# A change to a kernel

A Trainium2 kernel in raw Bass. Each change is traced through the code before it is run; then its result is given, and at the end why.

## The inputs

From the reference program:

~~~python
D_MODEL = 1024
BATCH = 1
SEQ = 1024
DEPTH = 1
DEC_BATCH = 8
DEC_SEQ = 1
PAST_LEN = 8192
PAGE_SIZE = 128
N_META = 16
EPS = 1e-6
GDN_HEADS = 4
GDN_DK = 128
GDN_DV = 128
GDN_CHUNK = 64
CONV_W = 4
GDN_QK_W = GDN_HEADS * GDN_DK
GDN_V_W = GDN_HEADS * GDN_DV
CONV_CH = 2 * GDN_QK_W + GDN_V_W
DA_HEADS = 4
DA_DQK = 64
DA_DV = 2 * DA_DQK
DA_QK_W = DA_HEADS * 2 * DA_DQK
DA_V_W = DA_HEADS * DA_DV
ROPE_DIM = DA_DQK // 4
ROPE_THETA = 500000.0
Q_BLOCK = 128
MIX_W = GDN_V_W + DA_V_W
PROJ_W = CONV_CH + GDN_V_W + 2 * GDN_HEADS + 2 * DA_QK_W + DA_V_W
N_GROUPS = 4
EXPERTS_PER_GROUP = 8
N_EXPERTS = N_GROUPS * EXPERTS_PER_GROUP
TOP_K = 2
D_EXPERT = 256
kernel_name = 'hymba_gdn_diffattn_hmoe_step'
~~~

The reference program's inputs, by name, type and shape:

~~~text
x_prompt: float32 [1, 1024, 1024]
x_sample: float32 [8, 1, 1024]
cache_k: float32 [1, 640, 128, 4, 128]
cache_v: float32 [1, 640, 128, 4, 128]
state_conv: float32 [1, 8, 3, 1536]
state_gdn: float32 [1, 8, 4, 128, 128]
page_table: int32 [8, 64]
meta_tokens: float32 [16, 1024]
w_norm_mix: float32 [1, 1024]
w_in: float32 [1, 1024, 3592]
w_conv: float32 [1, 4, 1536]
a_log: float32 [1, 4]
dt_bias: float32 [1, 4]
w_gnorm: float32 [1, 128]
lambda_q1: float32 [1, 64]
lambda_k1: float32 [1, 64]
lambda_q2: float32 [1, 64]
lambda_k2: float32 [1, 64]
w_subln: float32 [1, 128]
w_out: float32 [1, 1024, 1024]
w_norm_ffn: float32 [1, 1024]
w_group: float32 [1, 1024, 4]
w_expert: float32 [1, 1024, 32]
w_gate: float32 [1, 32, 1024, 256]
w_up: float32 [1, 32, 1024, 256]
w_down: float32 [1, 32, 256, 1024]
w_final: float32 [1024]
~~~

## The kernel

This version passes the check below. Parts that the changes do not touch are left out, as marked.

~~~python
import math
from contextlib import ExitStack, contextmanager
from dataclasses import dataclass
import numpy as np
import concourse.bass as bass
from concourse import mybir
F32 = mybir.dt.float32
I32 = mybir.dt.int32
BF16 = mybir.dt.bfloat16
U32 = mybir.dt.uint32
ALU = mybir.AluOpType
ACT = mybir.ActivationFunctionType
AX_X = mybir.AxisListType.X
P = 128
# ... lines 15 to 23 left out
H = 4
# ... lines 25 to 40 left out
G, EPG, NE, FE = 4, 8, 32, 256
# ... lines 42 to 60 left out
class Chain:
    def __init__(self, eng, sem, per):
        self.eng, self.sem, self.per, self.base, self.n = eng, sem, per, 0, 0
    def begin(self, t):
        self.base, self.n = t * self.per, 0
    def done(self, ins):
        self.n += 1
        ins.then_inc(self.sem, 1)
    def sync(self):
        self.eng.wait_ge(self.sem, self.base + self.n)
    def link(self, ins):
        self.done(ins)
        self.sync()
    def end(self):
        assert self.n == self.per, f"{self.sem}: {self.n} steps, {self.per} declared"
RSQRT_STEPS = 12
def rsqrt(nc, ch, y, x, tmp, scale, bias, times=1.0):
# ... lines 78 to 82 left out
        last = times if step == 2 else 1.0
# ... lines 84 to 86 left out
def bc(ap, *shape):
    return ap.to_broadcast(list(shape))
# ... lines 89 to 92 left out
LAST = TILES - 1
UNITS = [(0, LAST), (1, LAST)] + [(n, t) for n in range(2) for t in range(LAST)] + [(n, t) for n in range(2, len(COLS)) for t in (LAST, *range(LAST))]
TILE_ORDER = (LAST, *range(LAST))
# ... lines 96 to 103 left out
PLACES = {"pd_vals": 0, "pd_w": 8192, "pd_vn": 12352, "pd_o": 13376, "pd_keys": 13888, "pd_q": 22080, "pd_xT": 26176, "pd_w_in": 35392,
          "pd_out": 43584, "pd_x": 45632, "pd_xn": 47680, "pd_w_norm": 48704, "pd_s": 49728, "pd_e": 50768, "pd_kn": 51288, "pd_zero": 51800,
# ... lines 106 to 114 stand in the diff
RAM = 52256
def placed(ram, name, shape):
    at, n = PLACES[name], math.prod(shape[1:])
# ... lines 118 to 134 left out
def project_and_decode(nc, ps, A, keep, ident, ctx, own, ram):
    def sb(n, s, d=F32):
        return ctx.enter_context(nc.sbuf_tensor("pd_" + n, s, d))
    def at(n, s):
        return placed(ram, "pd_" + n, s)
    def sem(n):
        return own("pd_" + n)
    def kept(n):
        return keep.enter_context(nc.semaphore("pd_" + n))
# ... lines 144 to 172 left out
    c_loaded, d_loaded = sem("c_loaded"), sem("d_loaded")
# ... lines 174 to 190 left out
    def decode_sp(sp):
# ... lines 192 to 203 left out
        sp.dma_start(ident[:], A["ident"]).then_inc(c_loaded, 16)
        sp.dma_start(w_norm[:], A["w_norm_mix"].partition_broadcast(P)).then_inc(c_loaded, 16)
        load_w(0)
        load_x(1)
        for dst, src in [(lane[:], A["lane"])] + \
                        [(pages[g * P // CHUNK:(g + 1) * P // CHUNK, :], A["page_table"][g, :].partition_broadcast(P // CHUNK)) for g in range(CHUNK)]:
            sp.dma_start(dst, src).then_inc(d_loaded, 16)
        load_w(1)
        for dst, src in [(cos[:], A["cos_s"]), (sin[:], A["sin_s"]), (first[:], A["first"])] + \
                        [(lams[:, i, :], A[n].partition_broadcast(P)) for i, n in enumerate(("lambda_q1", "lambda_q2", "lambda_k1", "lambda_k2"))]:
            sp.dma_start(dst, src).then_inc(d_loaded, 16)
# ... lines 215 to 234 left out
        for j in range(STEPS + V_LAG):
            for u1 in units_of(j):
                while u <= u1 - 1:
# ... lines 238 to 241 left out
                    if UNITS[u] == (2, LAST):
# ... lines 243 to 261 left out
    def decode_pool(pool):
# ... lines 263 to 265 left out
        def keys_of(j):
            if j >= RING:
                pool.wait_ge(k_used, j - RING + 1)
            pool.indirect_dma_start(out=keys[:, j % RING].rearrange("p a c -> p (a c)"), out_offset=None,
                                    in_=A["cache_k"].rearrange("g (l a) c -> (g l) (a c)", a=CHUNK),
                                    in_offset=bass.IndirectOffsetOnAxis(ap=pages[:, j:j + 1], axis=0)).then_inc(k_loaded[j % RING], 16)
        def values_of(j):
            if j >= RING:
                pool.wait_ge(v_used, j - RING + 1)
            pool.indirect_dma_start(out=vals[:, j % RING].rearrange("p a c -> p (a c)"), out_offset=None,
                                    in_=A["cache_v"].rearrange("g (l a) c -> (g l) (a c)", a=CHUNK),
                                    in_offset=bass.IndirectOffsetOnAxis(ap=pages[:, j:j + 1], axis=0)).then_inc(v_loaded[j % RING], 16)
# ... lines 278 to 352 left out
    def decode_dve(dve):
        v = nc.vector
        ch = Chain(dve, steps, 0)
# ... lines 356 to 361 left out
        dve.wait_ge(c_loaded, 32)
# ... lines 363 to 376 left out
        cb, sb_ = (bc(a[:].rearrange("p (o j) -> p o j", o=1), BS, 16, HALF) for a in (cos, sin))
# ... lines 378 to 381 left out
        ch.done(v.tensor_tensor(x1, rot[:, 0], rot[:, 1], ALU.subtract))
# ... lines 383 to 388 left out
        ch.link(v.tensor_tensor(coef[:, 1:2], lexp[:, 1:2], lexp[:, 0:1], ALU.subtract))
        v.tensor_scalar(coef[:, 1:2], coef[:, 1:2], -LAM_INIT, None, ALU.add).then_inc(lam_ready, 1)
        def keys_times_query(j):
            dve.wait_ge(k_loaded[j % RING], 16 * (j // RING + 1))
            b = j // CHUNKS
            v.tensor_tensor(keys[:, j % RING], keys[:, j % RING], bc(q[:, b:b + 1, :], P, CHUNK, HW), ALU.mult).then_inc(k_mult, 1)
# ... lines 395 to 411 left out
        def shift(b):
            dve.wait_ge(mx_ready, b + 1)
            v.tensor_tensor(s[:, b % 2], s[:, b % 2], bc(mx[:].rearrange("p (o c) -> p o c", o=1), P, NP1, C), ALU.subtract).then_inc(s_ready, 1)
# ... lines 415 to 419 left out
        def weights(b):
            dve.wait_ge(lt_ready, b + 1)
            ch.link(v.reciprocal(r[:], lt[:]))
            ch.link(v.tensor_tensor(r[:].rearrange("p (h c) -> p h c", c=2), r[:].rearrange("p (h c) -> p h c", c=2), bc(coef[:].rearrange("p (o c) -> p o c", o=1), P, H, 2), ALU.mult))
            ch.link(v.tensor_tensor(e[:], e[:], bc(r[:].rearrange("p (o c) -> p o c", o=1), P, NP1, C), ALU.mult))
# ... lines 425 to 451 left out
    def decode_pe(pe):
        def turn(k):
# ... lines 454 to 456 left out
            for c in range(KD):
                last = pe.transpose(ps[:, c // 4, (c % 4) * P:(c % 4 + 1) * P], xn[:, c * P:(c + 1) * P], ident[:])
# ... lines 459 to 483 left out
        pe.wait_ge(c_loaded, 32)
# ... lines 485 to 493 left out
        for j in range(STEPS + V_LAG):
            for u in units_of(j):
                unit(u)
            if j >= V_LAG:
# ... lines 498 to 504 stand in the diff
    def sem(n):
        return own("gd_" + n)
    def kept(n):
        return keep.enter_context(nc.semaphore("gd_" + n))
# ... lines 509 to 515 stand in the diff
    a_log, dt_bias = at("a_log", [P, H]), at("dt_bias", [P, H])
    ab = at("ab", [P, TILES, 2 * H])
    ga, gb, gc = at("ga", [P, TILES, H]), at("gb", [P, TILES, H]), at("gc", [P, TILES, H])
# ... lines 519 to 522 left out
    ss, rn, rt = at("ss", [P, 2, 3 * H]), at("rn", [P, 3 * H]), at("rt", [P, 3 * H])
    gcol, glast, glg, eg, egl = (at(n, [P, H]) for n in ("gcol", "glast", "glg", "eg", "egl"))
    egrow = at("egrow", [P, 3, H, P])
# ... lines 526 to 537 stand in the diff
    g_loaded, w_loaded, c_loaded, od_loaded, od_ready = sem("g_loaded"), sem("w_loaded"), sem("c_loaded"), sem("od_loaded"), sem("od_ready")
    cs_loaded, z_loaded = sem("cs_loaded"), sem("z_loaded")
    gate_a, gate_b, gate_c = sem("gate_exp"), sem("gate_log"), sem("gates_ready")
    dsteps, asteps, psteps = sem("dve_steps"), sem("act_steps"), sem("pool_steps")
    conv_ready, th_ready, qkv_ready, sq_ready, qk_ready = (sem(n) for n in ("conv_ready", "th_ready", "qkv_ready", "sq_ready", "qk_ready"))
    ug_ready, g_ps, gcol_ready, egrow_ready, d_ready = (sem(n) for n in ("ug_ready", "g_ps", "gcol_ready", "egrow_ready", "d_ready"))
    glg_ready, egl_ready, kb_ready, vb_ready, kbg_ready, kw_ready, dtu_ready, qg_ready = (
# ... lines 545 to 560 stand in the diff
        return bc(a[:, t:t + 1, :].rearrange("p t (h o) -> p (t h) o", o=1), *HP)
    def columns(a):
# ... lines 563 to 568 stand in the diff
                         (rowmask[:], A["rowmask"]),
                         (a_log[:], A["a_log"].partition_broadcast(P)),
                         (dt_bias[:], A["dt_bias"].partition_broadcast(P))):
            sp.dma_start(dst, src).then_inc(g_loaded, 16)
# ... lines 573 to 580 left out
        def load_z(t):
            if t:
                sp.wait_ge(zs_ready, t)
# ... lines 584 to 590 stand in the diff
        load_z(0)
        for t in range(-1, TILES + 2):
# ... lines 593 to 609 left out
        sp.dma_start(A["p_gdn"].rearrange("h k v -> k h v"), S[:]).then_inc(out_done, 16)
        last = TILES - 1
        r0 = LP - last * P
        sp.dma_start(A["gates_s"][0], gu[r0:r0 + BS, last, :]).then_inc(out_done, 16)
        sp.dma_start(A["gates_s"][1], bu[r0:r0 + BS, last, :]).then_inc(out_done, 16)
        sp.wait_ge(out_done, 48 + 16 * BS)
# ... lines 616 to 622 stand in the diff
            if t:
                pool.wait_ge(turned_ps, 3 * t)
                pool.wait_ge(kbg_ready, t)
            pool.tensor_tensor(kb[:], qkv[:, t % 2, 1, :].rearrange("p (h j) -> p h j", h=H), per_head(beta, t), ALU.mult).then_inc(kb_ready, 1)
        def gate_z(t):
# ... lines 628 to 630 left out
            ch.link(pool.tensor_tensor(zs[:, t % 2, :], zt[:], z[:], ALU.mult))
            ch.link(pool.tensor_tensor(zs[:, t % 2, :], zs[:, t % 2, :], z[:], ALU.add))
# ... lines 633 to 643 stand in the diff
            pool.wait_ge(kb_ready, t + 1)
            if t >= 2:
                pool.wait_ge(s_ps, t - 1)
            pool.tensor_tensor(vb[:, par], qkv[:, par, 2, :].rearrange("p (h j) -> p h j", h=H), per_head(beta_v, t), ALU.mult).then_inc(vb_ready, 1)
            pool.tensor_tensor(kbg[:, par], kb[:], columns(eg), ALU.mult).then_inc(kbg_ready, 1)
# ... lines 649 to 651 left out
            pool.tensor_tensor(dtu[:], dt[:], matrix(upper[:]), ALU.mult).then_inc(dtu_ready, 1)
# ... lines 653 to 655 left out
            pool.tensor_tensor(qgT[:, par], qT[:], egrow[:, t % 3], ALU.mult).then_inc(qg_ready, 1)
# ... lines 657 to 664 left out
    def gdn_act(act):
        ch = Chain(act, asteps, 0)
# ... lines 667 to 679 left out
            act.activation(zt[:], z[:], ACT.Tanh, scale=0.5).then_inc(zt_ready, 1)
        def cumulated(t):
# ... lines 682 to 688 stand in the diff
            act.wait_ge(qkv_ready, t + 1)
            if t >= 2:
# ... lines 691 to 704 left out
        def minus_w(t):
            act.wait_ge(w_ps, t + 1)
            if t:
                act.wait_ge(u_ps, t)
            act.activation(nwT[:], bank(W_PS), ACT.Copy, scale=-1.0).then_inc(nw_ready, 1)
        def decays(t):
# ... lines 711 to 714 left out
            if t >= 3:
                act.wait_ge(s_ready, 4 * (t - 2))
                act.wait_ge(qg_ready, t - 2)
            act.activation(gcol[:], ps[:, GCOL, 0:H], ACT.Copy).then_inc(gcol_ready, 1)
            act.activation(glast[:].rearrange("p (h o) -> p h o", o=1), bank(GROW)[:, :, P - 1:P], ACT.Copy).then_inc(gcol_ready, 1)
            ch.done(act.activation(eg[:], ps[:, GCOL, 0:H], ACT.Exp))
            act.activation(egrow[:, t % 3], bank(GROW), ACT.Exp).then_inc(egrow_ready, 1)
        def decay_matrix(t):
# ... lines 723 to 726 left out
            for h in range(H):
                ch.done(act.activation(dt[:, h, :], bank(GROW)[:, h, :], ACT.Relu, scale=-1.0, bias=gcol[:, h:h + 1]))
            ch.sync()
            act.activation(dt[:], dt[:], ACT.Exp, scale=-1.0).then_inc(d_ready, 1)
        def copy_u(t):
            act.wait_ge(u_ps, t + 1)
            if t:
                act.wait_ge(s_ps, t)
            act.activation(u[:], bank(U_PS), ACT.Copy).then_inc(u_ready, 1)
# ... lines 736 to 740 left out
        def square_o(t):
# ... lines 742 to 746 left out
            for h in range(H):
                act.activation(osq[:, h, :], bank(O_PS)[:, h, :], ACT.Square, scale=DV ** -0.5, accum_out=ss[:, (t + 1) % 2, 2 * H + h:2 * H + h + 1]).then_inc(osq_ready, 1)
        def copy_turned(t):
            if t:
                act.wait_ge(kk_ps, t)
                act.wait_ge(qg_ready, t)
            for i, (dst, b) in enumerate(((kT, KT_PS), (qT, QT_PS), (kbT, KBT_PS))):
                act.wait_ge(turned_ps, 3 * t + i + 1)
                act.activation(dst[:], bank(b), ACT.Copy).then_inc(turned_ready, 1)
# ... lines 756 to 787 left out
    def gdn_dve(dve):
        v = nc.vector
        ch = Chain(dve, dsteps, 0)
        dve.wait_ge(g_loaded, 64)
        v.tensor_tensor(gc[:], ab[:, :, 0:H], bc(dt_bias[:].rearrange("p (o h) -> p o h", o=1), P, TILES, H), ALU.add).then_inc(gate_a, 1)
# ... lines 793 to 797 left out
        ch.link(v.tensor_tensor(beta[:], bu[:], bc(rowmask[:].rearrange("p (t o) -> p t o", o=1), P, TILES, H), ALU.mult))
        dve.wait_ge(gate_b, 2)
        ch.link(v.tensor_tensor(gc[:], gc[:], gb[:], ALU.add))
        ch.link(v.scalar_tensor_tensor(gu[:], gc[:], -1.0, bc(a_log[:].rearrange("p (o h) -> p o h", o=1), P, TILES, H), ALU.mult, ALU.mult))
        ch.link(v.tensor_tensor(gate[:], gu[:], bc(rowmask[:].rearrange("p (t o) -> p t o", o=1), P, TILES, H), ALU.mult))
        ch.done(v.tensor_scalar(beta_v[:], beta[:], 0.5, None, ALU.mult))
        ch.done(v.memset(qk_scale[:, 0:H], 0.5 * DK ** -0.5))
# ... lines 805 to 812 stand in the diff
            dve.wait_ge(od_loaded, 32)
            ch.done(v.tensor_tensor(odp[:, 0, :], odp[:, 0, :], odp[:, 1, :], ALU.add))
# ... lines 815 to 857 left out
        def to_last(t):
# ... lines 859 to 861 left out
            v.tensor_tensor(glg[:], glast[:], gcol[:], ALU.subtract).then_inc(glg_ready, 1)
        def lower(t):
            dve.wait_ge(kk_ps, t + 1)
            dve.wait_ge(d_ready, t + 1)
            v.tensor_tensor(LT[:, t % 2], bank(KK_PS), dt[:], ALU.mult).then_inc(lt_ready, 1)
            dve.wait_ge(dtu_ready, t + 1)
# ... lines 868 to 886 stand in the diff
            for h in range(H):
                v.scalar_tensor_tensor(S[:, h, :], S[:, h, :], egrow[:, t % 3, h, P - 1:P], bank(S_PS)[:, h, :], ALU.mult, ALU.add).then_inc(s_ready, 1)
            dve.wait_ge(s_ready, 4 * t + 4)
        def out_scaled(t):
# ... lines 891 to 894 left out
            v.tensor_tensor(on[:, t % 2], bank(O_PS), zs[:, t % 2, :].rearrange("p (h j) -> p h j", h=H), ALU.mult).then_inc(o_read, 1)
        for t in range(-2, TILES + 2):
            n = LEVELS[t] if there(t) else 0
# ... lines 898 to 944 left out
            if t == -2:
                constants()
# ... lines 947 to 953 stand in the diff
        def cumulate(t):
            pe.wait_ge(ug_ready, H * (t + 1))
            if t:
                pe.wait_ge(qk_done, t)
                pe.wait_ge(t0_ready, t)
            pe.matmul(ps[:, GCOL, 0:H], upper[:], gate[:, t, :], start=True, stop=True)
            pe.matmul(ps[:, GROW, :], ones[:], ug[:].rearrange("p h j -> p (h j)"), start=True, stop=True).then_inc(g_ps, 1)
        def turn(t):
# ... lines 962 to 964 left out
            for h in range(H):
                last = pe.transpose(bank(KT_PS)[:, h, :], qkv[:, t % 2, 1, h * P:(h + 1) * P], ident[:])
            last.then_inc(turned_ps, 1)
            pe.wait_ge(egrow_ready, t + 1)
            for h in range(H):
                last = pe.transpose(bank(QT_PS)[:, h, :], qkv[:, t % 2, 0, h * P:(h + 1) * P], ident[:])
# ... lines 971 to 973 left out
            for h in range(H):
                last = pe.transpose(bank(KBT_PS)[:, h, :], kb[:, h, :], ident[:])
            last.then_inc(turned_ps, 1)
        def products(t):
            pe.wait_ge(turned_ready, 3 * t + 3)
            for h in range(H):
                pe.matmul(bank(KK_PS)[:, h, :], kT[:, h, :], kbT[:, h, :], start=True, stop=True)
            for h in range(H):
                last = pe.matmul(bank(QK_PS)[:, h, :], kT[:, h, :], qT[:, h, :], start=True, stop=True)
            last.then_inc(kk_ps, 1)
        def turn_lower(t):
            pe.wait_ge(lt_ready, t + 1)
            for h in range(H):
                last = pe.transpose(bank(L_PS)[:, h, :], LT[:, t % 2, h, :], ident[:])
            last.then_inc(L_ps, 1)
        def lower_times_T(t, l):
            if l == 1:
# ... lines 991 to 998 stand in the diff
            if l == 1:
# ... lines 1000 to 1017 stand in the diff
            pe.wait_ge(vb_ready, t + 1)
# ... lines 1019 to 1025 stand in the diff
            pe.wait_ge(qg_ready, t + 1)
            pe.wait_ge(qk_done, t + 1)
            pe.wait_ge(u_ready, t + 1)
            for h in range(H):
                pe.matmul(bank(O_PS)[:, h, :], qgT[:, t % 2, h, :], S[:, h, :], start=True, stop=False)
                last = pe.matmul(bank(O_PS)[:, h, :], qkT[:, t % 2, h, :], u[:, h, :], start=False, stop=True)
            last.then_inc(o_ps, 1)
            pe.wait_ge(kw_ready, t + 1)
            for h in range(H):
                last = pe.matmul(bank(S_PS)[:, h, :], kw[:, t % 2, h, :], u[:, h, :], start=True, stop=True)
            last.then_inc(s_ps, 1)
        for t in range(-2, TILES + 1):
            n = LEVELS[t] if there(t) else 0
# ... lines 1039 to 1076 left out
def phase_decode_and_recurrence(nc, ps, A, keep, ident):
    with ExitStack() as ctx, own_semaphores(nc) as own:
        ram = ctx.enter_context(nc.sbuf_tensor("ram", [P, RAM], F32))
        done, decode_sp, decode_pool, decode_act, decode_dve, decode_pe = project_and_decode(nc, ps, A, keep, ident, ctx, own, ram)
        gdn_sp, gdn_pool, gdn_act, gdn_dve, gdn_pe = recurrence(nc, ps, A, keep, ident, ctx, own, ram, done)
# ... lines 1082 to 1102 left out
def phase_sample_gdn(nc, ps, A, keep, ident, arena, all_qk):
    N = BS * H
    with ExitStack() as ctx, own_semaphores(nc) as own:
        def sb(n, s, d=F32):
            return ctx.enter_context(nc.sbuf_tensor("sg_" + n, s, d))
        def sem(n):
            return own("sg_" + n)
        ones = sb("ones", [P, P])
# ... lines 1111 to 1136 left out
        with nc.Block() as block:
            @block.sync
            def _(sp):
                n = 0
                for dst, src in [(taps[:, 0:CONV_W - 1, :], A["state_conv"]),
# ... lines 1142 to 1146 left out
                                 (ones[:], A["ones"])]:
                    sp.dma_start(dst, src).then_inc(loaded, 16)
# ... lines 1149 to 1152 left out
                for dst, src in [(cos[:], A["cos"]), (sin[:], A["sin"]), (all_qk[:], all_rows[:, :, C_DQ:C_DQ + 2 * H * DV])]:
                    sp.dma_start(dst, src).then_inc(qk_loaded, 16)
# ... lines 1155 to 1187 left out
            def _(dve):
# ... lines 1189 to 1203 left out
                v.tensor_tensor(qk_rows, qk_rows, bc(rn[:].rearrange("p (h o) -> p h o", o=1), BS, 2 * H, DK), ALU.mult).then_inc(qkv_ready, 1)
                dve.wait_ge(eg_ready, 1)
                dve.wait_ge(zt_ready, 1)
                v.tensor_scalar(diag[:], ident[0:N, 0:N], eg[:], None, ALU.mult).then_inc(diag_ready, 1)
# ... lines 1208 to 1214 left out
                cb, sb_ = (bc(a[:].rearrange("p t (o j) -> p t o j", o=1), *sh) for a in (cos, sin))
# ... lines 1216 to 1219 left out
                ch.done(v.tensor_tensor(x1, rot[:, 0], rot[:, 1], ALU.subtract))
# ... lines 1221 to 1227 left out
                ch.link(v.tensor_tensor(u[:], rows[:, 2, :], u[:], ALU.subtract))
                ch.link(v.tensor_scalar(u[:], u[:], beta[:], None, ALU.mult))
                v.tensor_tensor(spread[:], bc(ident[0:N, 0:N].rearrange("p (i o) -> p i o", o=1), N, N, DV),
                                bc(u[:].rearrange("p (o j) -> p o j", o=1), N, N, DV), ALU.mult).then_inc(u_ready, 1)
                dve.wait_ge(turned_sb, 3)
                ch.link(v.tensor_tensor(state[:], state[:], bc(eb[:].rearrange("p (i o) -> p i o", o=1), P, N, DV), ALU.mult))
# ... lines 1234 to 1244 left out
            def _(pe):
                pe.wait_ge(loaded, 16 * LOADS)
                pe.wait_ge(rows_in, 16)
                pe.transpose(ps[:, 0, 0:N], rows[:, 1, :], ident[0:N, 0:N])
                pe.transpose(ps[:, 1, 0:N], rows[:, 0, :], ident[0:N, 0:N]).then_inc(turned, 1)
                pe.wait_ge(diag_ready, 1)
                pe.matmul(ps[:, 2, 0:N], ones[0:N, :], diag[:], start=True, stop=True).then_inc(diag_ready, 1)
# ... lines 1252 to 1268 left out
def phase_attention_and_mix(nc, ps, A, keep, ident, arena, x2, w_out, w_row, d_row, rows_of, slot_c, wt, gu_loaded):
    qk = x2
    with ExitStack() as ctx, own_semaphores(nc) as own:
        def sb(n, s, d=F32):
            return ctx.enter_context(nc.sbuf_tensor("am_" + n, s, d))
        def sem(n):
            return own("am_" + n)
        def kept(n):
            return keep.enter_context(nc.semaphore("am_" + n))
# ... lines 1278 to 1290 left out
        ones, strict = sb("ones", [P, P]), sb("strict", [P, P])
# ... lines 1292 to 1303 left out
        both, pre, rank = sb("both", [P, TILES, NE]), sb("pre", [P, TILES + 1, NE]), sb("rank", [P, TILES, NE])
# ... lines 1305 to 1331 left out
        TURN, W_PS, AV_PS = 2, 6, 7
# ... lines 1333 to 1342 left out
        with nc.Block() as block:
            @block.sync
            def _(sp):
# ... lines 1346 to 1352 left out
                for dst, src in [(causal[:], A["causal"]),
                                 (w_sub[:], A["w_subln"].partition_broadcast(P)), (coef[:], A["coef"])]:
                    sp.dma_start(dst, src).then_inc(loaded, 16)
                load(0)
                load(1)
                for dst, src in [(A["p_k"][0:last_tile * P, :].rearrange("(t p) c -> p t c", p=P), qk[:, 0:last_tile, HW:2 * HW]),
# ... lines 1359 to 1361 left out
                    sp.dma_start(dst, src).then_inc(stored, 16)
                sp.dma_start(w_out[:], A["w_out"].rearrange("(c p) n -> p c n", p=P)).then_inc(w_loaded, 16)
                for dst, src in [(ones[:], A["ones"]), (strict[:], A["strict"]),
# ... lines 1365 to 1368 left out
                    sp.dma_start(dst, src).then_inc(consts_loaded, 16)
# ... lines 1370 to 1393 left out
            def _(act):
# ... lines 1395 to 1402 left out
                def half_copied(dst, bank, i, done):
                    act.activation(dst[:, i * 512:(i + 1) * 512], ps[:, bank, :], ACT.Copy).then_inc(done, 1)
# ... lines 1405 to 1429 left out
                for n in range(-1, NU):
                    for i in range(max(2, len(groups[n])) if n >= 0 else 2):
                        if n >= 0 and i < len(groups[n]):
# ... lines 1433 to 1435 left out
                            act.activation(wT[:, g % 2, 0:(j1 - j0) * P], ps[:, W_PS, 0:(j1 - j0) * P], ACT.Copy).then_inc(wT_ready, 1)
# ... lines 1437 to 1453 left out
            def _(dve):
                v = nc.vector
                ch = Chain(dve, steps, 0)
                v.tensor_copy(ident_b[:], ident[:]).then_inc(mask_ready, 1)
# ... lines 1458 to 1480 left out
                def norm(k):
# ... lines 1482 to 1487 left out
                    v.tensor_tensor(ao[:, k % 2], ao[:, k % 2], bc(w_sub[:].rearrange("p (o j) -> p o j", o=1), P, H, DV), ALU.mult).then_inc(ao_ready, 1)
# ... lines 1489 to 1508 left out
                def chosen(m):
# ... lines 1510 to 1520 left out
                    v.tensor_tensor(dd[:], e8[:, 1:2], e8[:, 0:1], ALU.subtract).then_inc(g_in, 1)
# ... lines 1522 to 1563 left out
                vb = bc(valid[:].rearrange("p (t c e) -> p t c e", c=1, e=1), P, TILES, 2, NE)
# ... lines 1565 to 1616 left out
            def _(pe):
# ... lines 1618 to 1760 left out
                pe.matmul(ps[:, 1, 0:NE], ones[:], pre[:, TILES, :], start=True, stop=True).then_inc(rank_ps, 1)
# ... lines 1762 to 1775 left out
    for half in range(2):
# ... lines 1777 to 1780 left out
def phase_experts(nc, ps, A, keep, ident, arena, w_row, d_row, rows_of, gu_loaded):
    with ExitStack() as ctx, own_semaphores(nc) as own:
        def sb(n, s, d=F32):
            return ctx.enter_context(nc.sbuf_tensor("ex_" + n, s, d))
        def sem(n):
            return own("ex_" + n)
        def kept(n):
            return keep.enter_context(nc.semaphore("ex_" + n))
# ... lines 1789 to 1803 left out
        with nc.Block() as block:
            @block.sync
            def _(sp):
                for j in range(PAIRS):
                    sp.wait_ge(y0_ready, j + 1)
                    sp.wait_ge(y1_ready, j + 1)
                    for half in range(2):
                        s = (half * PAIRS + PAIR_ORDER[j]) * ST
                        sp.dma_start(A["ys"][s:s + ST, :], y[half * ST:(half + 1) * ST, j % 2, :]).then_inc(y_stored[j % 2], 16)
# ... lines 1813 to 1815 left out
            def _(pool):
                def rows(j):
                    if j >= XR:
                        pool.wait_ge(x_used, j - XR + 1)
                    pool.indirect_dma_start(out=xg[:, j % XR, :], out_offset=None, in_=A["hn"],
                                            in_offset=bass.IndirectOffsetOnAxis(ap=rows_of[:, PAIR_ORDER[j]:PAIR_ORDER[j] + 1], axis=0),
# ... lines 1822 to 1826 left out
                def down(j):
                    if j >= 2:
                        pool.wait_ge(y_ps, j - 1)
                    for half in range(2):
                        tile = half * PAIRS + PAIR_ORDER[j]
                        pool.indirect_dma_start(out=w_d[:, j % 2, half].rearrange("p c n -> p (c n)"), out_offset=None, in_=DOWN_ROWS,
                                                in_offset=bass.IndirectOffsetOnAxis(ap=d_row[:, tile:tile + 1], axis=0),
# ... lines 1834 to 1904 left out
            def _(pe):
                def turn(j):
# ... lines 1907 to 1910 left out
                    for c in range(KD):
                        last = pe.transpose(ps[:, c // 4, (c % 4) * P:(c % 4 + 1) * P], xv[:, c, :], ident[:])
                    last.then_inc(x_used, 1)
                def gate_up(j):
# ... lines 1915 to 1918 left out
                    for c in range(KD):
                        for half in range(2):
                            r = slice(half * ST, (half + 1) * ST)
                            last = pe.matmul(ps[r, GU_BANKS[j % 2], :].rearrange("p (g f) -> p g f", g=2), xT[:, j % 2, c * P + half * ST:c * P + (half + 1) * ST], w_gu[j % GU_RING][:, half, :, c, :],
# ... lines 1923 to 1927 left out
                for j in range(PAIRS):
# ... lines 1929 to 1934 left out
                    for c in range(NF):
                        last = pe.transpose(ps[:, 3, c * P:(c + 1) * P], hv[:, c, :], ident[:])
# ... lines 1937 to 1944 left out
                    for n in range(2):
                        for c in range(NF):
                            for half in range(2):
                                r = slice(half * ST, (half + 1) * ST)
                                last = pe.matmul(ps[r, 4 + n, :], hhT[:, c * P + half * ST:c * P + (half + 1) * ST], w_d[:, j % 2, half, c, n * 512:(n + 1) * 512],
                                                 start=(c == 0), stop=(c == NF - 1))
                    last.then_inc(y_ps, 1)
def phase_combine(nc, ps, A, keep, x2, slots, wt):
    with ExitStack() as ctx, own_semaphores(nc) as own:
        def sb(n, s, d=F32):
            return ctx.enter_context(nc.sbuf_tensor("co_" + n, s, d))
        def sem(n):
            return own("co_" + n)
        def kept(n):
            return keep.enter_context(nc.semaphore("co_" + n))
# ... lines 1960 to 1968 left out
        with nc.Block() as block:
# ... lines 1970 to 1977 left out
            def _(pool):
                for t in range(TILES):
                    if t >= NB:
                        pool.wait_ge(sum_ready, t - NB + 1)
                    for c, dst in ((0, ya), (1, yb)):
                        pool.indirect_dma_start(out=dst[:, t % NB, :], out_offset=None, in_=A["ys"],
                                                in_offset=bass.IndirectOffsetOnAxis(ap=slots[:, 2 * t + c:2 * t + c + 1], axis=0)).then_inc(y_loaded[t % NB], 16)
# ... lines 1985 to 2016 left out
def program(nc, A):
    with ExitStack() as ctx:
        ps = ctx.enter_context(nc.psum_tensor("ps", [P, 8, 512], F32))
        ident = ctx.enter_context(nc.sbuf_tensor("ident", [P, P], F32))
        phase_decode_and_recurrence(nc, ps, A, ctx, ident)
# ... lines 2022 to 2029 left out
        phase_sample_gdn(nc, ps, A, ctx, ident, arena, x2)
        with ExitStack() as mixer:
            w_out = mixer.enter_context(nc.sbuf_tensor("w_out", [P, KD, D], F32))
            phase_attention_and_mix(nc, ps, A, ctx, ident, arena, x2, w_out, w_row, d_row, rows_of, slot_c, wt, gu_loaded)
        phase_experts(nc, ps, A, ctx, ident, arena, w_row, d_row, rows_of, gu_loaded)
        phase_combine(nc, ps, A, ctx, x2, slot_c, wt)
def constants():
# ... lines 2037 to 2049 stand in the diff
    c["dump"] = np.where(row < ROWS, 0, SLOTS + r[:, None])[:, :, None] + np.where(row < ROWS, 0, P)[:, :, None] * np.arange(2)
    c["dump"] = c["dump"].astype(f)
    c["tok"] = (row - RPAD).astype(f)
    c["e_no"] = np.ascontiguousarray(np.broadcast_to(np.arange(NE, dtype=f), (P, NE)))
    c["e_group"] = np.ascontiguousarray(np.broadcast_to((np.arange(NE) // EPG).astype(f), (P, NE)))
    c["tile_no"] = np.ascontiguousarray(np.broadcast_to(np.arange(SLOT_TILES, dtype=f), (P, SLOT_TILES)))
    c["lane_p"] = r.astype(f)[:, None]
    in_chain = np.full(SLOT_TILES, f(NE * P))
    in_chain[[half * PAIRS + c0 for half in range(2) for c0 in CHAIN_STARTS]] = 0
    c["in_chain"] = np.ascontiguousarray(np.broadcast_to(in_chain, (P, SLOT_TILES)))
    c["first"] = np.where(r == 0, f(0), f(-BIG))[:, None]
    c["lane"] = np.ascontiguousarray(np.broadcast_to((r % (P // CHUNK)).astype(np.int32)[:, None], (P, BS * CHUNKS)))
    c["strict"] = (r[:, None] < r[None, :]).astype(f)
    c["causal"] = np.where(r[:, None] >= r[None, :], f(0), f(-BIG))
    inv_freq = f(ROPE_THETA) ** (-np.arange(HALF, dtype=f) * f(2) / f(4 * HALF // 2))
    pos = np.where(np.arange(RPAD) < LP, np.arange(RPAD), PAST).astype(f)
    ang = (pos[:, None] * inv_freq[None, :]).reshape(TILES, P, HALF).transpose(1, 0, 2)
    c["cos"], c["sin"] = np.ascontiguousarray(np.cos(ang)), np.ascontiguousarray(np.sin(ang))
    c["cos_s"], c["sin_s"] = (np.ascontiguousarray(np.broadcast_to(c[n][LP % P, TILES - 1], (BS, HALF))) for n in ("cos", "sin"))
    return c
def kernel(**inputs):
# ... lines 2071 to 2075 left out
    i = {n: _np.ascontiguousarray(a) for n, a in inputs.items()}
    arrays = {
        "x": _np.concatenate([i["meta_tokens"], i["x_prompt"][0], i["x_sample"][:, 0],
                              _np.zeros((RPAD + P - ROWS, D), i["x_prompt"].dtype)], axis=0),
# ... lines 2080 to 2083 left out
        "page_table": i["page_table"].reshape(BS * CHUNKS, CHUNK).T, "w_out": i["w_out"][0], "w_norm_ffn": i["w_norm_ffn"][0],
        "w_final": i["w_final"], **{n: i[n][0] for n in ("w_group", "w_expert", "w_down")},
        "w_gate_up": _np.concatenate([i[n][0].reshape(NE * P, KD * FE) for n in ("w_gate", "w_up")], axis=1),
        **{n: i[n][0] for n in ("lambda_q1", "lambda_k1", "lambda_q2", "lambda_k2")},
    }
    arrays["page_table"] = _np.ascontiguousarray(arrays["page_table"])
    arrays.update(constants())
    A = {}
    for n, a in arrays.items():
        A[n] = nc.dram_tensor("in_" + n, a.shape, _mybir.dt.from_np(a.dtype), kind="ExternalInput").ap()
    for n, shape in SCRATCH.items():
        A[n] = nc.dram_tensor("scr_" + n, shape, F32, kind="Internal").ap()
    for n, shape in OUTS.items():
        A[n] = nc.dram_tensor("out_" + n, shape, F32, kind="ExternalOutput").ap()
# ... lines 2098 to 2105 left out
~~~

## The check

Each version is built for the chip and then run in the instruction-level simulator with its race detector on. The run must end, and the outputs must be finite and agree with the reference within bounds. A version can fail by a data race, a semaphore race, a deadlock, NaN or inf, wrong values, a read of memory that it has not written, or a refusal by the build. The simulator fills memory that was never written with NaN and refuses most reads of bytes that still belong to an earlier tile.

## Change 1, to the kernel above

~~~diff
--- before.py
+++ after.py
@@ -106,9 +106,9 @@
           "gd_odp": 0, "gd_od": 512, "gd_dsq": 640, "gd_w_sub": 768, "gd_s1": 896, "gd_r1": 897, "gd_r2": 898,
           "gd_th": 13888, "gd_qkv": 15424, "gd_z": 18496, "gd_zt": 19008, "gd_zs": 19520, "gd_ug": 20544, "gd_kb": 21056, "gd_dt": 21568,
           "gd_vb": 22080, "gd_kbg": 23104, "gd_kw": 24128, "gd_dtu": 25152, "gd_osq": 25664,
-          "gd_w_conv": 26176, "gd_egrow": 32320, "gd_kT": 33856, "gd_qT": 34368, "gd_kbT": 34880, "gd_cs": 35392, "gd_TT": 41536,
+          "gd_w_conv": 26176, "gd_egrow": 32320, "gd_kT": 33856, "gd_qT": 34368, "gd_kbT": 34880, "gd_cs": 35392, "gd_TT": 41536, "gd_full": 42560,
           "gd_LT": 43584, "gd_prod": 44608, "gd_nwT": 45120, "gd_qgT": 45632, "gd_qkT": 46656, "gd_u": 47680, "gd_low": 48192, "gd_on": 48704,
-          "gd_levels": 49728, "gd_upper": 50624, "gd_ones": 50752, "gd_pairs_t": 50880, "gd_w_gn": 51008, "gd_S": 51288,
+          "gd_levels": 49728, "gd_upper": 50624, "gd_ones": 50752, "gd_w_gn": 51008, "gd_S": 51288,
           "gd_ab": 51800, "gd_ga": 51872, "gd_gb": 51908, "gd_gc": 51944, "gd_gate": 51980, "gd_beta": 52016, "gd_beta_v": 52052, "gd_gu": 52088, "gd_bu": 52124,
           "gd_ss": 52160, "gd_rn": 52184, "gd_rt": 52196, "gd_gcol": 52208, "gd_glast": 52212, "gd_glg": 52216, "gd_eg": 52220, "gd_egl": 52224,
           "gd_a_log": 52228, "gd_dt_bias": 52232, "gd_rowmask": 52236, "gd_qk_scale": 51136}
@@ -498,7 +498,10 @@
                 weigh(j - V_LAG)
     done = Decoded(mm_done, evac, k_used, w_ready, kn_used, zeroed, pv_done, o_copied, o_stored, sample_out)
     return done, decode_sp, decode_pool, decode_act, decode_dve, decode_pe
+HP_ = P // 2
+HALVES = (slice(0, HP_), slice(HP_, P))
 LEVELS = [6] * LAST + [max(1, (LP - LAST * P - 1).bit_length() - 1)]
+assert LEVELS[LAST] < 5
 def recurrence(nc, ps, A, keep, ident, ctx, own, ram, decode):
     def at(n, s):
         return placed(ram, "gd_" + n, s)
@@ -509,7 +512,8 @@
     HP = [P, H, P]
     HW = H * P
     upper, ones = at("upper", [P, P]), at("ones", [P, P])
-    levels, pairs_t = at("levels", [P, 7, P]), at("pairs_t", [P, P])
+    levels = at("levels", [P, 8, HP_])
+    pairs_t, ident_c = levels[:, 6, :], levels[:, 7, :]
     w_conv = at("w_conv", [P, CONV_W, CONV_CH])
     w_gn = at("w_gn", [P, DV])
     rowmask = at("rowmask", [P, TILES])
@@ -526,12 +530,13 @@
     ug, dt, dtu = at("ug", HP), at("dt", HP), at("dtu", HP)
     kb, kT, qT, kbT = at("kb", HP), at("kT", HP), at("qT", HP), at("kbT", HP)
     vb, kbg, kw, qgT, qkT, LT = (at(n, [P, 2, H, P]) for n in ("vb", "kbg", "kw", "qgT", "qkT", "LT"))
-    TT = at("TT", [P, 2, 2, H, P])
-    prod, nwT, u, S = at("prod", HP), at("nwT", HP), at("u", HP), at("S", HP)
+    TT, full = at("TT", [P, 2, 2, H, HP_]), at("full", [P, 2, H, P])
+    prod = at("prod", [P, H, HP_])
+    nwT, u, S = at("nwT", HP), at("u", HP), at("S", HP)
     qk_scale = at("qk_scale", [P, 2 * H])
     osq, on = at("osq", HP), at("on", [P, 2, H, P])
     z, zt, zs = at("z", [P, HW]), at("zt", [P, HW]), at("zs", [P, 2, HW])
-    low = at("low", HP)
+    low = at("low", [P, H, HP_])
     odp = at("odp", [BS * H, CHUNK, DV])
     od, dsq, w_sub = at("od", [BS * H, DV]), at("dsq", [BS * H, DV]), at("w_sub", [BS * H, DV])
     s1, r1, r2 = at("s1", [BS * H, 1]), at("r1", [BS * H, 1]), at("r2", [BS * H, 1])
@@ -545,16 +550,18 @@
         sem(n) for n in ("glg_ready", "egl_ready", "kb_ready", "vb_ready", "kbg_ready", "kw_ready", "dtu_ready", "qg_ready"))
     turned_ps, turned_ready, kk_ps, lt_ready, qk_done, L_ps, t0_ready = (
         sem(n) for n in ("turned_ps", "turned_ready", "kk_ps", "lt_ready", "qk_done", "L_ps", "t0_ready"))
-    p_ps, p_ready, d_ps, t_ready = sem("p_ps"), sem("p_ready"), sem("d_ps"), sem("t_ready")
+    p_ps, p_ready, d_ps, t_ready, full_ready = sem("p_ps"), sem("p_ready"), sem("d_ps"), sem("t_ready"), sem("full_ready")
     w_ps, nw_ready, u_ps, u_ready, o_ps, s_ps, s_ready = (sem(n) for n in ("w_ps", "nw_ready", "u_ps", "u_ready", "o_ps", "s_ps", "s_ready"))
     osq_ready, o_read, zt_ready, zs_ready, on_ready, rn_ready, t1_ready = (sem(n) for n in ("osq_ready", "o_read", "zt_ready", "zs_ready", "on_ready", "rn_ready", "t1_ready"))
     on_stored, out_done = kept("on_stored"), sem("out_done")
     GROW, GCOL = 1, 2
     KT_PS, QT_PS, KBT_PS, KK_PS, QK_PS, L_PS = 0, 2, 1, 0, 2, 1
-    D0, W_PS, U_PS, P_PS = 3, 5, 6, 7
+    D_PS, W_PS, U_PS, P_PS = 3, 5, 6, 7
     O_PS, S_PS = W_PS, U_PS
     def bank(b):
         return ps[:, b, :].rearrange("p (h j) -> p h j", h=H)
+    def half_bank(b, i=0):
+        return ps[:, b, i * H * HP_:(i + 1) * H * HP_].rearrange("p (h j) -> p h j", h=H)
     def there(t):
         return 0 <= t < TILES
     def per_head(a, t):
@@ -563,6 +570,8 @@
         return bc(a[:].rearrange("p (h o) -> p h o", o=1), *HP)
     def matrix(a):
         return bc(a.rearrange("p (o j) -> p o j", o=1), *HP)
+    def blocks(a, n=P):
+        return bc(a.rearrange("p (o j) -> p o j", o=1), n, H, HP_)
     def gdn_sp(sp):
         sp.wait_ge(decode.zeroed, 16)
         for dst, src in ((ab[:], A["proj"][CONV_W - 1:CONV_W - 1 + RPAD, C_A:C_A + 2 * H].rearrange("(t p) c -> p t c", p=P)),
@@ -584,7 +593,7 @@
             sp.dma_start(z[:], A["proj"][t * P + CONV_W - 1:(t + 1) * P + CONV_W - 1, C_Z:C_Z + HW]).then_inc(z_loaded, 16)
         load_cs(0)
         sp.wait_ge(decode.w_ready, BS)
-        for dst, src in ((upper[:], A["upper"]), (ones[:], A["ones"]), (levels[:], A["levels"]), (pairs_t[:], A["pairs_t"]),
+        for dst, src in ((upper[:], A["upper"]), (ones[:], A["ones"]), (levels[:], A["levels"]),
                          (w_gn[:], A["w_gnorm"].partition_broadcast(P))):
             sp.dma_start(dst, src).then_inc(c_loaded, 16)
         sp.wait_ge(decode.k_used, STEPS)
@@ -616,7 +625,7 @@
         sp.wait_ge(on_stored, 16 * TILES)
     def gdn_pool(pool):
         ch = Chain(pool, psteps, 0)
-        pool.wait_ge(c_loaded, 80)
+        pool.wait_ge(c_loaded, 64)
         pool.wait_ge(gate_c, 1)
         def key_times_beta(t):
             pool.wait_ge(qk_ready, 2 * H * (t + 1))
@@ -633,11 +642,13 @@
             zh = zs[:, t % 2, :].rearrange("p (h j) -> p h j", h=H)
             pool.tensor_tensor(zh, zh, matrix(w_gn[:]), ALU.mult).then_inc(zs_ready, 1)
         def first_level(t):
+            pool.wait_ge(qg_ready, t + 1)
             pool.wait_ge(lt_ready, t + 1)
             if t >= 2:
                 pool.wait_ge(u_ps, t - 1)
-            ch.link(pool.tensor_tensor(low[:], LT[:, t % 2], matrix(pairs_t[:]), ALU.mult))
-            pool.tensor_tensor(TT[:, t % 2, 1], matrix(ident[:]), low[:], ALU.subtract).then_inc(t1_ready, 1)
+            for r in HALVES:
+                ch.link(pool.tensor_tensor(low[r], LT[r, t % 2, :, r], blocks(pairs_t[r], HP_), ALU.mult))
+            pool.tensor_tensor(TT[:, t % 2, 1], blocks(ident_c), low[:], ALU.subtract).then_inc(t1_ready, 1)
         def operands(t):
             par = t % 2
             pool.wait_ge(egrow_ready, t + 1)
@@ -682,7 +693,7 @@
             if t:
                 act.wait_ge(g_ps, t)
             else:
-                act.wait_ge(c_loaded, 80)
+                act.wait_ge(c_loaded, 64)
             for h in range(H):
                 act.activation(ug[:, h, :], upper[:], ACT.Copy, scale=gate[:, t, h:h + 1]).then_inc(ug_ready, 1)
         def square_qk(t):
@@ -805,8 +816,9 @@
         ch.done(v.memset(qk_scale[:, H:2 * H], 0.5))
         ch.sync()
         def constants():
-            dve.wait_ge(c_loaded, 80)
+            dve.wait_ge(c_loaded, 64)
             ch.link(v.tensor_scalar(w_gn[:], w_gn[:], 0.5, None, ALU.mult))
+            ch.link(v.memset(full[:], 0.0))
             v.memset(S[:], 0.0).then_inc(gate_c, 1)
             dve.wait_ge(gate_c, 1)
         def sample_norm():
@@ -868,19 +880,37 @@
             v.tensor_tensor(qkT[:, t % 2], bank(QK_PS), dtu[:], ALU.mult).then_inc(qk_done, 1)
         def first_level(t):
             dve.wait_ge(L_ps, t + 1)
-            ch.link(v.scalar_tensor_tensor(TT[:, t % 2, 0], bank(L_PS), -1.0, matrix(levels[:, 0, :]), ALU.mult, ALU.mult))
-            v.tensor_tensor(TT[:, t % 2, 0], TT[:, t % 2, 0], matrix(ident[:]), ALU.add).then_inc(t0_ready, 1)
+            for r in HALVES:
+                ch.done(v.scalar_tensor_tensor(TT[r, t % 2, 0], bank(L_PS)[r, :, r], -1.0, blocks(levels[r, 0, :], HP_), ALU.mult, ALU.mult))
+            ch.sync()
+            v.tensor_tensor(TT[:, t % 2, 0], TT[:, t % 2, 0], blocks(ident_c), ALU.add).then_inc(t0_ready, 1)
             dve.wait_ge(t0_ready, t + 1)
         def masked(t, l):
             dve.wait_ge(p_ps, 6 * t + l)
-            v.tensor_tensor(prod[:], bank(P_PS), bc(levels[:, l:l + 1, :], *HP), ALU.mult).then_inc(p_ready, 1)
+            if l < 6:
+                v.tensor_tensor(prod[:], half_bank(P_PS), blocks(levels[:, l, :]), ALU.mult).then_inc(p_ready, 1)
+            else:
+                lower_half = HALVES[1]
+                v.tensor_copy(prod[lower_half], half_bank(P_PS)[lower_half]).then_inc(p_ready, 1)
+        def to_full(t):
+            if t >= 2:
+                dve.wait_ge(u_ps, t - 1)
+            for r in HALVES:
+                v.tensor_tensor(full[r, t % 2, :, r], TT[r, t % 2, 1], half_bank(D_PS, 1)[r], ALU.subtract).then_inc(full_ready, 1)
         def merged(t, l):
             dve.wait_ge(d_ps, 6 * t + l)
-            if l < LEVELS[t]:
-                a = TT[:, t % 2].rearrange("p a h j -> p a (h j)")
-                v.tensor_tensor(a, a, ps[:, D0:D0 + 2, :], ALU.subtract).then_inc(t_ready, 1)
+            upper_half, lower_half = HALVES
+            if l == 6:
+                v.tensor_scalar(full[upper_half, t % 2, :, lower_half], half_bank(D_PS)[upper_half], -1.0, None, ALU.mult).then_inc(t_ready, 1)
+            elif l == 5:
+                v.tensor_tensor(TT[upper_half, t % 2, 0], TT[upper_half, t % 2, 0], half_bank(D_PS)[upper_half], ALU.subtract).then_inc(t_ready, 1)
+                to_full(t)
+            elif l == LEVELS[t]:
+                to_full(t)
+                v.memset(full[upper_half, t % 2, :, lower_half], 0.0).then_inc(t_ready, 1)
             else:
-                v.tensor_tensor(TT[:, t % 2, 1], TT[:, t % 2, 1], bank(D0 + 1), ALU.subtract).then_inc(t_ready, 1)
+                a = TT[:, t % 2].rearrange("p a h j -> p (a h j)")
+                v.tensor_tensor(a, a, ps[:, D_PS, :], ALU.subtract).then_inc(t_ready, 1)
             dve.wait_ge(t_ready, 6 * t + l)
         def state(t):
             dve.wait_ge(s_ps, t + 1)
@@ -947,7 +977,7 @@
             if t == TILES:
                 sample_norm()
     def gdn_pe(pe):
-        pe.wait_ge(c_loaded, 80)
+        pe.wait_ge(c_loaded, 64)
         pe.wait_ge(gate_c, 1)
         pe.wait_ge(decode.evac, len(UNITS))
         pe.wait_ge(decode.o_copied, BS - 1)
@@ -991,8 +1021,13 @@
                 pe.wait_ge(t0_ready, t + 1)
             else:
                 pe.wait_ge(t_ready, 6 * t + l - 1)
+            upper_half, lower_half = HALVES
             for h in range(H):
-                last = pe.matmul(bank(P_PS)[:, h, :], LT[:, t % 2, h, :], TT[:, t % 2, 0, h, :], start=True, stop=True)
+                if l == 6:
+                    last = pe.matmul(half_bank(P_PS)[lower_half, h, :], LT[upper_half, t % 2, h, lower_half], TT[upper_half, t % 2, 0, h, :], start=True, stop=True)
+                    continue
+                for r in HALVES:
+                    last = pe.matmul(half_bank(P_PS)[r, h, :], LT[r, t % 2, h, r], TT[r, t % 2, 0, h, :], start=True, stop=True)
             last.then_inc(p_ps, 1)
         def merge(t, l):
             pe.wait_ge(p_ready, 6 * t + l)
@@ -1000,18 +1035,27 @@
                 pe.wait_ge(t1_ready, t + 1)
                 if t == 0:
                     pe.wait_ge(decode.o_copied, BS)
+            upper_half, lower_half = HALVES
+            if l == 6:
+                pe.wait_ge(full_ready, 2 * t + 2)
             for h in range(H):
+                if l == 6:
+                    last = pe.matmul(half_bank(D_PS)[upper_half, h, :], prod[lower_half, h, :], full[lower_half, t % 2, h, lower_half], start=True, stop=True)
+                    continue
                 if l < LEVELS[t]:
-                    pe.matmul(bank(D0)[:, h, :], TT[:, t % 2, 1, h, :], prod[:, h, :], start=True, stop=True)
-                last = pe.matmul(bank(D0 + 1)[:, h, :], prod[:, h, :], TT[:, t % 2, 1, h, :], start=True, stop=True)
+                    for r in HALVES:
+                        pe.matmul(half_bank(D_PS)[r, h, :], TT[r, t % 2, 1, h, :], prod[r, h, :], start=True, stop=True)
+                for r in HALVES:
+                    last = pe.matmul(half_bank(D_PS, 1)[r, h, :], prod[r, h, :], TT[r, t % 2, 1, h, :], start=True, stop=True)
             last.then_inc(d_ps, 1)
         def w_of(t):
             pe.wait_ge(t_ready, 6 * t + LEVELS[t])
+            pe.wait_ge(full_ready, 2 * t + 2)
             pe.wait_ge(kbg_ready, t + 1)
             if t:
                 pe.wait_ge(o_read, t)
             for h in range(H):
-                last = pe.matmul(bank(W_PS)[:, h, :], kbg[:, t % 2, h, :], TT[:, t % 2, 1, h, :], start=True, stop=True)
+                last = pe.matmul(bank(W_PS)[:, h, :], kbg[:, t % 2, h, :], full[:, t % 2, h, :], start=True, stop=True)
             last.then_inc(w_ps, 1)
         def u_of(t):
             pe.wait_ge(nw_ready, t + 1)
@@ -1019,7 +1063,7 @@
             if t:
                 pe.wait_ge(s_ready, 4 * t)
             for h in range(H):
-                pe.matmul(bank(U_PS)[:, h, :], TT[:, t % 2, 1, h, :], vb[:, t % 2, h, :], start=True, stop=False)
+                pe.matmul(bank(U_PS)[:, h, :], full[:, t % 2, h, :], vb[:, t % 2, h, :], start=True, stop=False)
                 last = pe.matmul(bank(U_PS)[:, h, :], nwT[:, h, :], S[:, h, :], start=False, stop=True)
             last.then_inc(u_ps, 1)
         def out_and_state(t):
@@ -2037,13 +2081,14 @@
     r = np.arange(P)
     f = np.float32
     c = {"ident": np.eye(P, dtype=f), "ones": np.ones((P, P), f), "upper": (r[:, None] <= r[None, :]).astype(f)}
-    levels = np.zeros((P, 7, P), f)
-    for l in range(7):
-        s = 1 << l
-        b = r // s
+    half = np.arange(HP_)
+    levels = np.zeros((HP_, 8, HP_), f)
+    for l in range(6):
+        b = half >> l
         levels[:, l, :] = (b[:, None] // 2 == b[None, :] // 2) & (b[:, None] % 2 == 1) & (b[None, :] % 2 == 0)
-    c["levels"] = levels
-    c["pairs_t"] = np.ascontiguousarray(levels[:, 0, :].T)
+    levels[:, 6, :] = levels[:, 0, :].T
+    levels[:, 7, :] = np.eye(HP_, dtype=f)
+    c["levels"] = np.concatenate([levels, levels], axis=0)
     c["rowmask"] = (r[:, None] + P * np.arange(TILES)[None, :] < LP).astype(f)
     row = r[:, None] + P * np.arange(TILES)[None, :]
     c["valid"] = (row < ROWS).astype(f)
~~~

### Trace

**1. The hunks, in order.**
- PLACES: gd_full at 42560; gd_pairs_t dropped.
- Constants HP_=64, HALVES, and an assert on LEVELS[LAST].
- levels becomes [P,8,64]; its slices 6 and 7 are pairs_t and ident_c.
- TT, prod and low narrow to 64 columns; full is [P,2,H,P].
- Semaphore full_ready added; D0 (banks 3 and 4) becomes D_PS (bank 3); half_bank and blocks added.
- SP loads four constants instead of five; c_loaded waits go from 80 to 64 on Pool, ACT, DVE and PE.
- Pool first_level waits on qg_ready and works on the two diagonal halves.
- DVE: memset of full in constants, then first_level, masked, to_full and merged.
- PE: lower_times_T, merge, w_of, u_of.
- Host: levels array rebuilt.

**2. Placement.** TT takes 2*2*4*64 = 1024 words, 41536 to 42560. full takes 2*4*128 = 1024, 42560 to 43584, where gd_LT begins. levels takes 512, 49728 to 50240, below gd_upper at 50624. prod and low shrink in place. Nothing among the gd names overlaps.

**3. Is the early memset of full safe against the decode phase?** The bytes 42560..43584 are the tail of pd_w_in (35392..43584). Formerly they were first written in first_level; now constants() writes them at t == -2. Before it stands `dve.wait_ge(c_loaded, 64)`. SP issues those loads after `load_cs(0)`, whose target gd_cs (35392..41536) also lies in pd_w_in, covering its first half and half of its second. Any wait that frees gd_cs from the projection's matmuls precedes the constant loads in SP's program, so DVE inherits it through c_loaded. The wait itself is in omitted lines, but load_cs already needed the same weight ring free, and the memset comes later than it. No separate violation can be shown.

**4. Constant counts.** The list is upper, ones, levels, w_gn: 4*16 = 64. All four printed waits say 64. The host array is concatenated to [128,8,64], matching the tile. Levels 0 to 5 use half>>l; slice 6 is the transpose of level 0, slice 7 is eye(64), both repeated on partitions 64..127. The reads through pairs_t and ident_c have the levels DMA as writer, covered by c_loaded.

**5. Algebra for a full tile.** LEVELS = 6 for t = 0..7. LP = 1040, so the last tile has 16 rows: 15 has bit length 4, level 3, and the assert holds. With L in PSUM and LT its transpose, TT[0] = I - L*mask and TT[1] its transpose, per diagonal block. For l = 1..5, P = LT[r,r]^T @ T = L_rr T, masked; D half 0 is T@prod and D half 1 is prod^T@T^T. The flat subtraction orders (a h j) as 2*4*64 = 512, the same as half_bank's i*256 offsets. At l = 6, P on partitions 64..127 is L21 T11; D on partitions 0..63 is prod^T @ T22^T, and its negation lands in full[0:64, 64:128]. That is the transpose of -T22 L21 T11, as needed. The block full[64:128, 0:64] stays zero from the memset, for both parities.

**6. Last tile, t = 8, levels 1 to 3.** For l = 1 and 2 both D halves are written and subtracted. At l = 3, `if l < LEVELS[t]` is false; only half 1 is written, and `elif l == LEVELS[t]` reads only half 1 through to_full. The off-diagonal block of parity 0, left by tile 6, is cleared by memset, whose t_ready reaches 51. w_of waits 6*8+3 = 51. Values agree.

**7. Does PE read full too early?** At l = 5 DVE issues the TT[upper,0] update with t_ready, then two to_full writes with full_ready. lower_times_T(6) reads only TT[0:64,0], covered by t_ready 6t+5. merge(6) reads full[64:128,64:128] and overwrites D_PS; it has `pe.wait_ge(full_ready, 2 * t + 2)`, so both the write and the D_PS reads precede it. t = 0 gives 2, t = 4 gives 10, t = 8 gives 18, one pair per tile. w_of waits on both semaphores; u_of follows it on PE.

**8. Reuse two tiles later.** to_full(t) waits `u_ps, t - 1`, so u_of(t-2) has finished with full. Could this wait deadlock? Pool's first_level(t) already carries the same wait, and PE's merge(t,1) waits t1_ready t+1; DVE reaches l = 5, or l = 3 on the last tile, only after that merge. The condition is already met. TT[1] is rewritten by Pool after the same u_ps, which follows full_ready and hence to_full's reads. TT[0] was read last by matmuls counted in p_ps, which DVE waited for. prod at l = 6 is overwritten after d_ps 6t+5.

**9. The new Pool wait.** `pool.wait_ge(qg_ready, t + 1)` is met by Pool's own qgT instruction. If first_level(t) ran before that instruction, Pool would stop for ever. The loop (lines 657 to 664) is left out. qgT needs egrow and qT; qT is copied before products, and lt_ready comes after products, so issuing qgT first is consistent with the dataflow. No printed line places first_level earlier. The open risk stays here. As an ordering, the wait also puts tile t-1's read of low before the new writes if the loop runs tile by tile.

**10. Operand legality and PSUM.** Each DVE and Pool operand pair starts at the same partition, 0 or 64, so no two inputs sit in different quadrants. PE's lhsT and rhs share a start: 0/0 or 64/64; outputs start at 0 or 64. For l < 6, row tiles 0 and 64 write one bank at once but different quadrants. The Trainium skill's PSUM page quotes a vendor rule against different row tiles sharing a bank, yet its measured errors for row tiles concern one bank × quadrant, and here the quadrants are disjoint. At l = 6 row tile 0 writes quadrants 2 and 3 of bank 7, but masked(5) and t_ready stand between it and earlier row-64 writes; D_PS likewise through full_ready. Every matmul is start and stop, so cleared bits harm no open sum.

**11. PE completion counts.** With two halves per head, `last` is the lower-half matmul of h = 3. The skill's TensorE page states that matmuls complete in program order, so one increment covers all of them. DVE's first_level uses two ch.done and one ch.sync before reading TT[0]; Pool links each half before TT[1]. No wait is short.

**12. Weighing.** No printed line yields a fault. The riskiest new access is PE's read of full in merge(6) and w_of, closed by `pe.wait_ge(full_ready, 2 * t + 2)`. Remaining doubt lies in the unseen Pool order against qg_ready and in the row-tile pair within one bank. The forecast is that the version passes.

Verdict before the run: it passes the check (chance of passing: 80 in 100).

### Result

The version passed the check. It also gave the right result on a Trainium2 chip.

## Why change 1 passed

A near version failed with a data race:

~~~text
RaceCondition: Serialization hazard (Pool instruction with Q7 core 4 reading SBUF partitions 64-79 then Pool instruction with Q7 core 0 reading SBUF partitions 64-79): the earlier instruction is Pool instruction #286 and engine Pool is only synchronized with Pool instructions through #281 when the current instruction issues; two Q7 cores both reading, or both writing, the same 16 SBUF partitions at the same time can corrupt data and hang the Pool engine (seen on trn2 hardware). Make the Pool engine wait for the earlier instruction's completion before it issues the current one.
Earlier instruction:
[cut]
~~~

From that version to this one:

~~~diff
--- before.py
+++ after.py
@@ -643,10 +643,10 @@
             pool.tensor_tensor(zh, zh, matrix(w_gn[:]), ALU.mult).then_inc(zs_ready, 1)
         def first_level(t):
+            pool.wait_ge(qg_ready, t + 1)
             pool.wait_ge(lt_ready, t + 1)
             if t >= 2:
                 pool.wait_ge(u_ps, t - 1)
             for r in HALVES:
-                ch.done(pool.tensor_tensor(low[r], LT[r, t % 2, :, r], blocks(pairs_t[r], HP_), ALU.mult))
-            ch.sync()
+                ch.link(pool.tensor_tensor(low[r], LT[r, t % 2, :, r], blocks(pairs_t[r], HP_), ALU.mult))
             pool.tensor_tensor(TT[:, t % 2, 1], blocks(ident_c), low[:], ALU.subtract).then_inc(t1_ready, 1)
         def operands(t):
~~~

The easiest place to break is Pool's `first_level`. The instruction with `r = slice(64, 128)` reads `LT[r, t % 2, :, r]` and `pairs_t[r]` from partition 64, so its core 0 serves partitions 64-79. In a full-height Pool instruction, core 4 serves those partitions. Program order alone does not keep two Q7 cores apart, as the Trainium skill's GPSIMD page says. The rule that two cores must not both read, or both write, the same 16 partitions at once comes from the message.

The near version failed there: core 4 reading 64-79 in instruction #286, then core 0 reading 64-79, with Pool synchronized only through #281. The message, cut as printed, does not name the pair in code. Likely #286 is the full-height `qgT` multiply that increments `qg_ready`, and the later one is the lower-half product.

This version adds `pool.wait_ge(qg_ready, t + 1)` before the halves, so that multiply has completed. It also waits after each half with `ch.link`. The near version already waited before the full-height write of `TT[:, t % 2, 1]`, through `ch.sync()`. Neither the added wait nor the link per half was run without the other, so how much each does is not shown.

The trace in hindsight. The forecast was right, but the real risk was not closed. Step 9 quoted the added wait, `pool.wait_ge(qg_ready, t + 1)`, yet treated it as a possible deadlock and an ordering for `low`. It never asked which Q7 core serves partitions 64-79 in a half-height instruction. Step 11 noted the link after each half only as a data dependency. Step 12 named PE's read of `full` instead.

One sentence of step 10 is too broad: "Every matmul is start and stop" holds for the level matmuls, but `u_of` and the `O_PS` sums use `stop=False` and then `start=False`. Each head's sum closes before the next head starts, so its conclusion stands. Steps 3 and 9 rested partly on left-out lines: the freeing of the projection buffer and Pool's loop order. The pass settles both for the simulated run: no deadlock on `qg_ready`, and no race at the memset of `full`. The row-tile pair in one bank passed the check, and the result was right on the chip.

To carry over. When a full-height Pool instruction is split into partition ranges, count the Q7 cores from each operand's start partition, and check that Pool waits for the completion of earlier instructions in which another core reads the same 16 partitions that it reads, or writes the same 16 that it writes.
